# A change to a kernel

A Trainium2 kernel in raw Bass for eight cores. Each change is traced through the code before it is run; then its result is given, and at the end why.

## The reference

~~~python
import jax, jax.numpy as jnp
from jax import lax
import numpy as np
D_MODEL = 2048
BATCH = 8
SEQ = 2048
DEPTH = 4
CHUNK = 64
QBLK = 128
EPS = 1e-6
A_HEADS = 8
A_NOPE = 128
A_ROPE = 64
A_VDIM = 128
A_QLORA = 512
A_KVLORA = 256
ROPE_THETA = 10000.0
B_HEADS = 8
B_HDIM = 128
B_PREV = 8
B_BAND = (B_PREV + 1) * CHUNK
REL_CLIP = 128
SG_WIDTH = D_MODEL
SG_GROUPS = 8
SG_LEN = 128
A_WIDTH = A_HEADS * A_VDIM
B_WIDTH = B_HEADS * B_HDIM
AB_WIDTH = A_WIDTH + B_WIDTH
AB_IN = A_QLORA + A_KVLORA + A_ROPE + 3 * B_WIDTH + AB_WIDTH
N_EVEN = (DEPTH + 1) // 2
N_ODD = DEPTH // 2
kernel_name = "hybrid_mla_bandattn_gmlp_sandwich_adaln"
def rmsnorm(x, g):
    xf = x.astype(jnp.float32)
    y = xf * lax.rsqrt(jnp.mean(xf * xf, axis=-1, keepdims=True) + EPS)
    return y.astype(x.dtype) * g
def layernorm(x, g, b):
    xf = x.astype(jnp.float32)
    mu = jnp.mean(xf, axis=-1, keepdims=True)
    var = jnp.mean(jnp.square(xf - mu), axis=-1, keepdims=True)
    return ((xf - mu) * lax.rsqrt(var + EPS)).astype(x.dtype) * g + b
def rope(x, pos):
    half = x.shape[-1] // 2
    freqs = ROPE_THETA ** (-jnp.arange(half, dtype=jnp.float32) / half)
    ang = pos[:, None] * freqs[None, :]
    cos = jnp.cos(ang)[:, None, :].astype(x.dtype)
    sin = jnp.sin(ang)[:, None, :].astype(x.dtype)
    x1, x2 = x[..., :half], x[..., half:]
    return jnp.concatenate([x1 * cos - x2 * sin, x1 * sin + x2 * cos], axis=-1)
def chunk_causal_attention(q, k, v):
    bsz, s_len, h, dk = q.shape
    nb = s_len // QBLK
    scale = dk ** -0.5
    qb = q.reshape(bsz, nb, QBLK, h, dk).swapaxes(0, 1)
    kchunk = jnp.arange(s_len) // CHUNK
    def one(args):
        qi, i = args
        s = jnp.einsum('bqhd,bkhd->bhqk', qi, k, preferred_element_type=jnp.float32) * scale
        qchunk = (i * QBLK + jnp.arange(QBLK)) // CHUNK
        mask = kchunk[None, :] <= qchunk[:, None]
        p = jax.nn.softmax(jnp.where(mask, s, -jnp.inf), axis=-1)
        return jnp.einsum('bhqk,bkhd->bqhd', p.astype(v.dtype), v)
    o = lax.map(one, (qb, jnp.arange(nb)))
    return o.swapaxes(0, 1).reshape(bsz, s_len, h, v.shape[-1])
def chunk_band_attention(q, k, v, rel_table):
    bsz, s_len, h, d = q.shape
    nc = s_len // CHUNK
    scale = d ** -0.5
    pad = ((0, 0), (B_PREV * CHUNK, 0), (0, 0), (0, 0))
    kp = jnp.pad(k, pad)
    vp = jnp.pad(v, pad)
    rel = (B_PREV * CHUNK + jnp.arange(CHUNK))[:, None] - jnp.arange(B_BAND)[None, :]
    bias = rel_table[:, jnp.clip(rel, -REL_CLIP, REL_CLIP) + REL_CLIP].astype(jnp.float32)
    def one(i):
        qi = lax.dynamic_slice_in_dim(q, i * CHUNK, CHUNK, axis=1)
        kb = lax.dynamic_slice_in_dim(kp, i * CHUNK, B_BAND, axis=1)
        vb = lax.dynamic_slice_in_dim(vp, i * CHUNK, B_BAND, axis=1)
        s = jnp.einsum('bqhd,bkhd->bhqk', qi, kb, preferred_element_type=jnp.float32) * scale + bias[None]
        valid = (i - B_PREV) * CHUNK + jnp.arange(B_BAND) >= 0
        p = jax.nn.softmax(jnp.where(valid[None, None, None, :], s, -jnp.inf), axis=-1)
        return jnp.einsum('bhqk,bkhd->bqhd', p.astype(vb.dtype), vb)
    o = lax.map(one, jnp.arange(nc))
    return o.swapaxes(0, 1).reshape(bsz, s_len, h, d)
def mla_band_mixer(h, w_in, g_q, w_uq, g_kv, w_ukv, rel_table, w_out, pos):
    bsz, s_len, _ = h.shape
    z = h @ w_in
    o1 = A_QLORA
    o2 = o1 + A_KVLORA
    o3 = o2 + A_ROPE
    o4 = o3 + B_WIDTH
    o5 = o4 + B_WIDTH
    o6 = o5 + B_WIDTH
    cq, ckv, kr, bq, bk, bv, gate = jnp.split(z, [o1, o2, o3, o4, o5, o6], axis=-1)
    q = (rmsnorm(cq, g_q) @ w_uq).reshape(bsz, s_len, A_HEADS, A_NOPE + A_ROPE)
    q = jnp.concatenate([q[..., :A_NOPE], rope(q[..., A_NOPE:], pos)], axis=-1)
    kv = (rmsnorm(ckv, g_kv) @ w_ukv).reshape(bsz, s_len, A_HEADS, A_NOPE + A_VDIM)
    kr = rope(kr[:, :, None, :], pos)
    k = jnp.concatenate([kv[..., :A_NOPE], jnp.broadcast_to(kr, (bsz, s_len, A_HEADS, A_ROPE))], axis=-1)
    oa = chunk_causal_attention(q, k, kv[..., A_NOPE:]).reshape(bsz, s_len, A_WIDTH)
    shp = (bsz, s_len, B_HEADS, B_HDIM)
    ob = chunk_band_attention(bq.reshape(shp), bk.reshape(shp), bv.reshape(shp), rel_table)
    ob = ob.reshape(bsz, s_len, B_WIDTH)
    y = jnp.concatenate([oa, ob], axis=-1) * jax.nn.silu(gate)
    return y @ w_out
def spatial_gating_mixer(h, w_in, ln_g, ln_b, w_s, b_s, w_out):
    bsz, s_len, _ = h.shape
    u, v, gate = jnp.split(h @ w_in, 3, axis=-1)
    v = layernorm(v, ln_g, ln_b)
    n = s_len // SG_LEN
    dg = SG_WIDTH // SG_GROUPS
    v = v.reshape(bsz, n, SG_LEN, SG_GROUPS, dg)
    cpos = jnp.arange(SG_LEN) // CHUNK
    mask = cpos[None, :] <= cpos[:, None]
    ws = jnp.where(mask[None], w_s, jnp.zeros((), w_s.dtype))
    sv = jnp.einsum('gij,bnjgd->bnigd', ws, v) + b_s.T[:, :, None]
    y = u * sv.reshape(bsz, s_len, SG_WIDTH) * jax.nn.silu(gate)
    return y @ w_out
def setup_inputs(seed: int = 0) -> dict:
    key = jax.random.key(seed)
    ks = jax.random.split(key, 20)
    f32 = jnp.float32
    nrm = lambda k, shp, s: jax.random.normal(k, shp, f32) * s
    return {
        "x": nrm(ks[0], (BATCH, SEQ, D_MODEL), 1.0),
        "c": nrm(ks[1], (BATCH, D_MODEL), 1.0),
        "w_mod": nrm(ks[2], (DEPTH, D_MODEL, 3 * D_MODEL), 0.5 * D_MODEL ** -0.5),
        "b_mod": nrm(ks[3], (DEPTH, 3 * D_MODEL), 0.01),
        "g_pre": 1.0 + nrm(ks[4], (DEPTH, D_MODEL), 0.05),
        "g_post": 1.0 + nrm(ks[5], (DEPTH, D_MODEL), 0.05),
        "ab_w_in": nrm(ks[6], (N_EVEN, D_MODEL, AB_IN), D_MODEL ** -0.5),
        "a_g_q": 1.0 + nrm(ks[7], (N_EVEN, A_QLORA), 0.05),
        "a_w_uq": nrm(ks[8], (N_EVEN, A_QLORA, A_HEADS * (A_NOPE + A_ROPE)), A_QLORA ** -0.5),
        "a_g_kv": 1.0 + nrm(ks[9], (N_EVEN, A_KVLORA), 0.05),
        "a_w_ukv": nrm(ks[10], (N_EVEN, A_KVLORA, A_HEADS * (A_NOPE + A_VDIM)), A_KVLORA ** -0.5),
        "b_rel_bias": nrm(ks[11], (N_EVEN, B_HEADS, 2 * REL_CLIP + 1), 0.5),
        "ab_w_out": nrm(ks[12], (N_EVEN, AB_WIDTH, D_MODEL), AB_WIDTH ** -0.5),
        "sg_w_in": nrm(ks[13], (N_ODD, D_MODEL, 3 * SG_WIDTH), D_MODEL ** -0.5),
        "sg_ln_g": 1.0 + nrm(ks[14], (N_ODD, SG_WIDTH), 0.05),
        "sg_ln_b": nrm(ks[15], (N_ODD, SG_WIDTH), 0.01),
        "sg_w_s": nrm(ks[16], (N_ODD, SG_GROUPS, SG_LEN, SG_LEN), 0.5 * SG_LEN ** -0.5),
        "sg_b_s": 1.0 + nrm(ks[17], (N_ODD, SG_GROUPS, SG_LEN), 0.05),
        "sg_w_out": nrm(ks[18], (N_ODD, SG_WIDTH, D_MODEL), SG_WIDTH ** -0.5),
    }
def reference(x, c, w_mod, b_mod, g_pre, g_post, ab_w_in, a_g_q, a_w_uq, a_g_kv, a_w_ukv,
              b_rel_bias, ab_w_out, sg_w_in, sg_ln_g, sg_ln_b, sg_w_s, sg_b_s, sg_w_out):
    pos = jnp.arange(x.shape[1], dtype=jnp.float32)
    cs = jax.nn.silu(c)
    for l in range(DEPTH):
        mod = cs @ w_mod[l] + b_mod[l]
        shift, scale, gate = jnp.split(mod[:, None, :], 3, axis=-1)
        h = rmsnorm(x, g_pre[l]) * (1 + scale) + shift
        i = l // 2
        if l % 2 == 0:
            y = mla_band_mixer(h, ab_w_in[i], a_g_q[i], a_w_uq[i], a_g_kv[i], a_w_ukv[i],
                               b_rel_bias[i], ab_w_out[i], pos)
        else:
            y = spatial_gating_mixer(h, sg_w_in[i], sg_ln_g[i], sg_ln_b[i], sg_w_s[i],
                                     sg_b_s[i], sg_w_out[i])
        x = x + gate * rmsnorm(y, g_post[l])
    return x
~~~

## The kernel

This version passes the check below. Parts that the changes do not touch are left out, as marked.

~~~python
import numpy as np
from contextlib import ExitStack
import concourse.bass as bass
import concourse.mybir as mybir
from concourse.bass_utils import run_bass_kernel_spmd
F32 = mybir.dt.float32
BF16 = mybir.dt.bfloat16
AF = mybir.ActivationFunctionType
ALU = mybir.AluOpType
S = 2048
D = 2048
DEPTH = 4
# ... lines 13 to 34 left out
class Prog:
# ... lines 36 to 74 left out
    def op(self, eng, fn, r=(), w=(), wp=(), sig=True, dma=False):
# ... lines 76 to 81 left out
        if eng != "pe":
            xs = [t for t in (*r, *w, *wp) if t.psum]
# ... lines 84 to 96 left out
        else:
            xs = ()
# ... lines 99 to 174 left out
def build(depth=DEPTH):
    Tok.ALL = []
    nc = bass.Bass("TRN2", target_bir_lowering=False)
    def din(name, shape, dt=F32):
        return nc.dram_tensor(name, list(shape), dt, kind="ExternalInput").ap()
    def dscr(name, shape, dt):
        return nc.dram_tensor(name, list(shape), dt).ap()
    x_in = din("x", [S, D])
    ccol = din("ccol", [128, 16])
    w_mod = din("w_mod", [4, D, 6144])
    b_mod = din("b_mod", [4, 6144])
    g_pre = din("g_pre", [4, D])
    g_post = din("g_post", [4, D])
    ab_w_in = din("ab_w_in", [2, D, 5952])
# ... lines 189 to 204 left out
    XS = [dscr("XA", [S, D], F32), dscr("XB", [S, D], F32)]
    MODROW = dscr("MODROW", [4, 3, D], F32)
    VR = dscr("VR", [S, D], F32)
    es = ExitStack()
    with es:
        def sb(name, shape, dt):
            return es.enter_context(nc.sbuf_tensor(name, list(shape), dt))
        RG = [sb("RG0", [128, 32800], BF16), sb("RG1", [128, 32800], BF16)]
        G = [RG[r][:, 0:32768].rearrange("p (k t) -> p k t", t=2048) for r in range(2)]
        W = sb("W", [128, 16384], BF16)
        R = sb("R", [128, 11 * 2048 + 32], BF16)
        PS = es.enter_context(nc.psum_tensor("PS", [128, 4096], F32))
# ... lines 217 to 221 left out
        ccol_t = sb("ccol_t", [128, 16], F32)
        P = Prog(nc, es)
        GT = [[[Tok("G%d_%d_%d" % (r, k, t)) for t in range(16)] for k in range(16)] for r in range(2)]
# ... lines 225 to 228 left out
        PS_t = [Tok("PS%d" % i, psum=True) for i in range(8)]
        c_t = Tok("consts")
# ... lines 231 to 233 left out
        X_t = {id(XS[0]): [Tok("XA%d" % i) for i in range(16)], id(XS[1]): [Tok("XB%d" % i) for i in range(16)],
               id(out): [Tok("out%d" % i) for i in range(16)], id(x_in): [Tok("xin%d" % i) for i in range(16)]}
        MR_t = [[Tok("MR%d_%d" % (l, k)) for k in range(3)] for l in range(4)]
        VR_t = [Tok("VR%d" % i) for i in range(16)]
        def gt(r, ks, ts_):
            return [GT[r][k][t] for k in ks for t in ts_]
        T16 = range(16)
        def Rb(a, n):
            x = 32 if a >= 24 else 0
            assert a >= 24 or a + n <= 24
            return R[:, a * 512 + x:(a + n) * 512 + x]
        def Rf(a, n):
            return Rb(a, n).bitcast(F32)
        def RT(a, n):
            ks = []
            for k in range(a, a + n):
                if 16 <= k < 24:
                    ks += V_t[(k - 16) * 1024 // 1032:((k - 15) * 1024 - 1) // 1032 + 1]
                else:
                    ks.append(Rt[k])
            return list(dict.fromkeys(ks))
        def Wb(a, n):
            return W[:, a * 512:(a + n) * 512]
        def Wf(a, n):
            return Wb(a, n).bitcast(F32)
        def WT(a, n):
            return Wt[a:a + n]
        def bank(b):
            return PS[:, b * 512:(b + 1) * 512]
        def mm(o, lhsT, rhs, start, stop, r, w, sig, skip=False):
            if skip:
                P.op("pe", lambda e: e.matmul(o, lhsT, rhs, start=start, stop=stop, skip_group_check=True), r=r, w=w, sig=sig)
            else:
                P.op("pe", lambda e: e.matmul(o, lhsT, rhs, start=start, stop=stop), r=r, w=w, sig=sig)
        def act(o, i, func, r, w=(), wp=(), bias=None, scale=None, accum=None):
            kw = {}
            if bias is not None:
                kw["bias"] = bias
            if scale is not None:
                kw["scale"] = scale
            if accum is not None:
                kw["accum_out"] = accum
            P.op("act", lambda e: e.activation(out=o, in_=i, func=func, **kw), r=r, w=w, wp=wp)
        def ts(eng, o, i, s1, s2, op0, op1, r, w=(), wp=()):
# ... lines 278 to 281 left out
        def stt(eng, o, i0, sc, i1, op0, op1, r, w=(), wp=()):
            P.op(eng, lambda e: e.scalar_tensor_tensor(o, i0, sc, i1, op0, op1), r=r, w=w, wp=wp)
        def tt(eng, o, i0, i1, op, r, w=(), wp=()):
            P.op(eng, lambda e: e.tensor_tensor(o, i0, i1, op), r=r, w=w, wp=wp)
        def cp(eng, o, i, r, w=(), wp=()):
            P.op(eng, lambda e: e.tensor_copy(o, i), r=r, w=w, wp=wp)
        def recip(o, i, r, w=(), wp=()):
            P.op("dve", lambda e: e.reciprocal(o, i), r=r, w=w, wp=wp)
        def mset(eng, o, val, w=(), wp=()):
            P.op(eng, lambda e: e.memset(o, val), w=w, wp=wp)
        def dma(q, o, i, r=(), w=(), wp=()):
            P.op(q, lambda e: e.dma_start(out=o, in_=i), r=r, w=w, wp=wp, dma=True)
        def dmaT(o, i, r=(), w=(), wp=()):
            P.op("sp", lambda e: e.dma_start_transpose(out=o, in_=i), r=r, w=w, wp=wp, dma=True)
        rr = {"bank": 0, "st": 0}
        def nb():
            b = rr["bank"] % 8
            rr["bank"] += 1
            return b
# ... lines 301 to 304 left out
        def tile(t):
            return slice(t * 128, (t + 1) * 128)
        def rstd_of(c, s_, n, k=0):
            act(st[:, c + k + 1:c + k + 2], st[:, c + k:c + k + 1], AF.Sqrt, r=s_, w=s_, bias=EPS, scale=1.0 / n)
            recip(st[:, c + k + 2:c + k + 3], st[:, c + k + 1:c + k + 2], r=s_, w=s_)
            return st[:, c + k + 2:c + k + 3]
        def wload(view, src, toks):
            dma("pool", view, src.rearrange("(k p) c -> p k c", p=128), w=toks)
        def strip_rows(v):
            return v.rearrange("(j c) -> j c", c=512).unsqueeze(1).to_broadcast([4, 32, 512])
        def mod_load(l, k, s, buf, toks):
            wload(buf.rearrange("p (k c) -> p k c", c=2048), w_mod[l, s * 256:(s + 1) * 256, k * 2048:(k + 1) * 2048], toks)
        def mod_mm(l, k, s, buf, toks, b, gtile, gtoks):
            if gtile is None and s == 0:
                dma("sp", acc[:], strip_rows(b_mod[l, k * 2048:(k + 1) * 2048]), w=[acc_t])
            if gtile is not None and s == 3:
                dma("sp", gtile, strip_rows(b_mod[l, k * 2048:(k + 1) * 2048]), w=gtoks)
            bv = buf.rearrange("p (k c) -> p k c", c=2048)
            for q in range(2):
                kc = 2 * s + q
                for j in range(4):
                    mm(bank(b)[32 * j:32 * j + 32, :], csrep[:, kc * 32:kc * 32 + 32], bv[:, q, j * 512:(j + 1) * 512], q == 0, q == 1,
                       r=toks + [c_t], w=[PS_t[b]], sig=(q == 1))
            if gtile is not None and s == 0:
                cp("dve", acc[:], bank(b), r=[PS_t[b]], w=[acc_t])
            else:
                tt("dve", acc[:], acc[:], bank(b), ALU.add, r=[PS_t[b], acc_t], w=[acc_t])
            if gtile is not None and s == 5:
                tt("dve", acc[:], acc[:], gtile, ALU.add, r=[acc_t] + gtoks, w=[acc_t])
                if k:
                    dma("sp", gtile, strip_rows(g_pre[l] if k == 1 else g_post[l]), w=gtoks)
            if s == 7:
                res, rest = (acc[:], [acc_t]) if gtile is None else (gtile, gtoks)
                if k == 1:
                    stt("dve", gtile, acc[:], 1.0, gtile, ALU.add, ALU.mult, r=[acc_t] + gtoks, w=gtoks)
                elif k == 2:
                    tt("dve", gtile, acc[:], gtile, ALU.mult, r=[acc_t] + gtoks, w=gtoks)
                elif gtile is not None:
                    cp("dve", gtile, acc[:], r=[acc_t], w=gtoks)
                dma("sp", MODROW[l, k].rearrange("(j c) -> j c", c=512), res[0:128:32, :], r=rest, w=[MR_t[l][k]])
        def rep_row(v):
            return v.unsqueeze(0).to_broadcast([128, v.shape[0]])
        def consts():
            dma("sp", ccol_t[:], ccol[:, :], wp=[c_t])
            dma("sp", crep_t[:], crep[:, :], wp=[c_t])
            act(ccol_t[:], ccol_t[:], AF.Silu, r=[c_t], w=[c_t])
            cp("dve", csrep[:].rearrange("p (k c) -> p k c", c=32), ccol_t[:].unsqueeze(2).to_broadcast([128, 16, 32]), r=[c_t], w=[c_t])
        A_KB, B_KB = 8, 16
        HT_ = [("R", 40), ("W", 24)]
        def b3(v):
            return v.rearrange("p (a b) -> p a b", b=256)
        def xbuf(t, hx):
            k = (t + 2) % 3
            if k == 2:
                return b3(Wf(16, 8)), WT(16, 8)
            if hx is None:
                return b3(Rf(24 + 8 * k, 8)), RT(24 + 8 * k, 8)
            return G[hx][:, 8 * k:8 * k + 8, 1024:1536].bitcast(F32), gt(hx, range(8 * k, 8 * k + 8), range(8, 12))
        def htbuf(t):
            k, a = HT_[t % 2]
            return (Rb(a, 4), RT(a, 4)) if k == "R" else (Wb(a, 4), WT(a, 4))
        def load_ab(l):
            dma("sp", Rf(A_KB, 8), rep_row(MODROW[l, 1]), r=[MR_t[l][1]], w=RT(A_KB, 8))
            dma("sp", Rf(B_KB, 8), rep_row(MODROW[l, 0]), r=[MR_t[l][0]], w=RT(B_KB, 8))
        def h_scale(x, xt, ht, htt):
            c, s_ = newst()
# ... lines 371 to 378 stand in the diff
            def loadx(t):
                x, xt = xbuf(t, hx)
                dma("sp", x, b3(Xcur[tile(t), :]), r=[X_t[id(Xcur)][t]], w=xt)
            def chain_a(t):
                bs = 4 * (t % 2)
                ps = PS[:, bs * 512:(bs + 4) * 512]
                pt = PS_t[bs:bs + 4]
                x, xt = xbuf(t, hx)
                c, s_ = newst()
                act(G[yr][:, :, tile(t)], ps.rearrange("p (k c) -> p k c", c=128), AF.Square, r=pt, w=s_ + gt(yr, T16, [t]), accum=st[:, c:c + 1])
                rs = rstd_of(c, s_, D)
                stt("dve", ps, ps, rs, Rf(0, 8), ALU.mult, ALU.mult, r=s_ + RT(0, 8), w=pt)
                tt("dve", x, x, b3(ps), ALU.add, r=pt + xt, w=xt)
                dma("sp", b3(Xnext[tile(t), :]), x, r=xt, w=[X_t[id(Xnext)][t]])
            def chain_b(t):
                x, xt = xbuf(t, hx)
                ht, htt = htbuf(t)
                h_scale(x, xt, ht, htt)
                h_shift(x, xt, ht, htt, yr, t)
            loadx(0)
            dma("sp", Rf(0, 8), rep_row(MODROW[l, 2]), r=[MR_t[l][2]], w=RT(0, 8))
            loadx(1)
            loadx(2)
            if not last:
                load_ab(l + 1)
            for t in range(16):
                bs = 4 * (t % 2)
                for cg in corder:
                    for n in range(begun.get(cg, 0) if begun and t == 0 else 0, 16):
                        out_mm(yr, wout, t, cg, n, ym)
                chain_a(t)
                if last:
                    if t + 3 < 16:
                        loadx(t + 3)
                else:
                    if t >= 1:
                        chain_b(t - 1)
                        if t + 2 < 16:
                            loadx(t + 2)
            if not last:
                chain_b(15)
        def out_mm(yr, wout, t, cg, n, ym):
            b = 4 * (t % 2) + cg
            wv, wt = wout(cg, n)
            mm(bank(b), G[yr][:, ym[n], tile(t)], wv, n == 0, n == 15, r=[GT[yr][ym[n]][t]] + wt, w=[PS_t[b]], sig=(n == 15))
        YC = [0, 1, 2, 3, 4, 5, 6, 8, 9, 7, 10, 11, 12, 13, 14, 15]
        def load_lowrank_rows(i):
            dma("sp", Wf(28, 2), rep_row(a_g_q[i]), w=WT(28, 2))
            dma("sp", Wf(30, 1), rep_row(a_g_kv[i]), w=WT(30, 1))
        def load_lowrank_rest(i):
            wload(Wb(0, 10).rearrange("p (k c) -> p k c", c=320), ab_w_in[i, :, 512:832], WT(0, 10))
            for kc in range(4):
                dma("pool", Wb(12 + kc, 1).rearrange("p (h c) -> p h c", c=64),
                    a_w_uq[i, kc * 128:(kc + 1) * 128, :].rearrange("p (h c) -> p h c", c=192)[:, :, 128:192], w=WT(12 + kc, 1))
        def cq_tile(t, hr, yr, wcq, wcqt, late=None):
            b = nb()
            for kc in range(16):
                mm(bank(b), G[hr][:, kc, tile(t)], wcq[:, kc, :], kc == 0, kc == 15, r=[GT[hr][kc][t]] + wcqt(kc), w=[PS_t[b]], sig=(kc == 15))
            k = t % 6
            ch, q = 1 + k // 2, k % 2
            sg = G[yr][:, ch, q * 512:(q + 1) * 512]
            sgt = gt(yr, [ch], range(4 * q, 4 * q + 4))
# ... lines 441 to 443 left out
            stt("dve", sg, bank(b), rs, Wf(28, 2), ALU.mult, ALU.mult, r=[PS_t[b]] + s_ + WT(28, 2), w=sgt)
            def put():
                dmaT(G[yr][:, 12:16, tile(t)], sg, r=sgt, w=gt(yr, range(12, 16), [t]))
# ... lines 447 to 450 left out
        def ckv_pass(hr, yr):
            Y = G[yr]
            RC, RS = Rf(0, 4), Rf(4, 4)
            SG = (12, 14, 20, 22)
            def stage(t):
                a = SG[t % 4]
                return Rb(a, 2), RT(a, 2)
            for t in range(4):
                sv, svt = stage(t)
                mset("dve", sv[:, 832:960], 0.0, w=svt)
            def swap(v):
                return v[:, ::-1, :]
            def ckv(t):
                b = nb()
                for kc in range(16):
                    mm(bank(b)[:, 0:320], G[hr][:, kc, tile(t)], Wb(0, 10)[:, kc * 320:(kc + 1) * 320], kc == 0, kc == 15,
                       r=[GT[hr][kc][t]] + WT(0, 10), w=[PS_t[b]], sig=(kc == 15))
                sv, svt = stage(t)
                c, s_ = newst()
                tmp, tmt = Rf(36 + t % 2, 1), RT(36 + t % 2, 1)
# ... lines 471 to 474 left out
                tt("dve", tmp[:, 0:64], kr, RC[:, cs], ALU.mult, r=[PS_t[b]] + RT(0, 4), w=tmt)
                tt("dve", tmp[:, 64:128].rearrange("p (a c) -> p a c", c=32), swap(kr.rearrange("p (a c) -> p a c", c=32)),
                   RS[:, cs].rearrange("p (a c) -> p a c", c=32), ALU.mult, r=[PS_t[b]] + RT(4, 4), wp=tmt)
                stt("dve", sv[:, 512:768], bank(b)[:, 0:256], rs, Wf(30, 1), ALU.mult, ALU.mult, r=[PS_t[b]] + s_ + WT(30, 1), wp=svt)
                both = sv[:, 768:1024].rearrange("p (a c) -> p a c", c=64)[:, 0:4:3, :]
                tt("pool", both, tmp[:, 0:64].unsqueeze(1).to_broadcast([128, 2, 64]), tmp[:, 64:128].unsqueeze(1).to_broadcast([128, 2, 64]), ALU.add,
                   r=tmt, wp=svt)
            def qr(t):
                b = nb()
                for kc in range(4):
                    mm(bank(b), Y[:, 12 + kc, tile(t)], Wb(12 + kc, 1), kc == 0, kc == 3, r=[GT[yr][12 + kc][t]] + WT(12 + kc, 1), w=[PS_t[b]], sig=(kc == 3))
                sv, svt = stage(t)
                a1, a2 = 28 + 2 * (t % 2), 32 + 2 * (t % 2)
                m1, m1t, m2, m2t = Rf(a1, 2), RT(a1, 2), Rf(a2, 2), RT(a2, 2)
                cs = slice(t * 64, (t + 1) * 64)
                pv = bank(b).rearrange("p (h c) -> p h c", c=64)
                tt("dve", m1.rearrange("p (h c) -> p h c", c=64), pv, RC[:, cs].unsqueeze(1).to_broadcast([128, 8, 64]), ALU.mult,
                   r=[PS_t[b]] + RT(0, 4), w=m1t)
                pw = bank(b).rearrange("p (h a c) -> p h a c", a=2, c=32)[:, :, ::-1, :]
                tt("dve", m2.rearrange("p (h a c) -> p h a c", a=2, c=32), pw,
                   RS[:, cs].rearrange("p (a c) -> p a c", c=32).unsqueeze(1).to_broadcast([128, 8, 2, 32]), ALU.mult,
                   r=[PS_t[b]] + RT(4, 4), w=m2t)
                tt("pool", sv[:, 0:512], m1, m2, ALU.add, r=m1t + m2t, wp=svt)
                dmaT(Y[:, 4:12, tile(t)], sv, r=svt, w=gt(yr, range(4, 12), [t]))
# ... lines 499 to 501 left out
        def even_layer(i, l, hr, mods, lowrank, wout):
            yr = 1 - hr
            H, Y = G[hr], G[yr]
            w_in = ab_w_in[i]
            ROPE_C = [4, 5, 6, 7]
            yc = YC
            def ldg(n):
                a = 16 + 8 * (n % 2) if n < 8 else 16 + 4 * (n % 2)
                wload(Wb(a, 4).rearrange("p (k c) -> p k c", c=128), w_in[:, 3904 + n * 128:4032 + n * 128], WT(a, 4))
            def ldw(n):
                if n < 8:
                    a = 16 + 8 * (n % 2)
                    wload(Wb(a + 4, 1).rearrange("p (k c) -> p k c", c=128), a_w_uq[i, :, n * 192:n * 192 + 128], WT(a + 4, 1))
                    wload(Wb(a + 5, 1).rearrange("p (k c) -> p k c", c=256), a_w_ukv[i, :, n * 256:(n + 1) * 256], WT(a + 5, 1))
                else:
                    m, p = n - 8, n % 2
                    for a, c0 in ((4 * p, 832), (8 + 4 * p, 1856)):
                        wload(Wb(a, 4).rearrange("p (k c) -> p k c", c=128), w_in[:, c0 + m * 128:c0 + (m + 1) * 128], WT(a, 4))
            def ldv(p):
                wload(Wb(24, 8).rearrange("p (k c) -> p k c", c=256), w_in[:, 2880 + p * 256:2880 + (p + 1) * 256], WT(24, 8))
            def ldtb(m):
                a = 24 + 2 * (m % 2)
                v = Rf(a, 2)[:, 0:384]
                dma("sp", v, tb43[i, m], w=RT(a, 2))
                ts("dve", v, v, crep_t[:, i * 8 + m:i * 8 + m + 1], 128.0 ** 0.5, ALU.subtract, ALU.mult, r=RT(a, 2) + [c_t], w=RT(a, 2))
# ... lines 527 to 529 left out
            gate_done = set()
# ... lines 531 to 549 left out
            def evac(eng, o, b, cols, w):
                if eng == "act":
                    act(o, bank(b)[:, cols], AF.Copy, r=[PS_t[b]], w=w)
                else:
                    cp("dve", o, bank(b)[:, cols], r=[PS_t[b]], w=w)
# ... lines 555 to 570 left out
            def proj(nkc, wv, wt, rhs, tg, done):
                def one(kc):
                    def f(b, last):
                        rv, rt = rhs(kc, tg)
                        mm(bank(b), wv[:, kc, :], rv, kc == 0, last, r=wt + rt, w=[PS_t[b]], sig=last)
                    return f
                return group([(one(kc), 1.0) for kc in range(nkc)], done)
            def rhs_h(kc, tg):
                return H[:, kc, tg * 512:(tg + 1) * 512], gt(hr, [kc], range(4 * tg, 4 * tg + 4))
# ... lines 580 to 719 left out
            mq = list(mods)
# ... lines 721 to 724 left out
            def mbuf(k):
                if k < n_a:
                    a = 8 * (k % 2)
                    return Wb(a, 8), WT(a, 8)
                return RG[yr][:, 12 * 2048:14 * 2048], gt(yr, [12, 13], T16)
            def m_load():
                k = mstate["load"]
                mstate["load"] += 1
                buf, toks = mbuf(k)
                mod_load(*mq[k], buf, toks)
            def m_mm():
                k = mstate["mm"]
                mstate["mm"] += 1
                buf, toks = mbuf(k)
# ... lines 739 to 808 left out
            def pv_stage(x):
# ... lines 810 to 812 left out
                for j in range(c0 // 128, c1 // 128):
# ... lines 814 to 816 left out
                    mm(o, pt[:, j * 128:(j + 1) * 128], vv[:, kt, :], idx == 0 and j % 2 == 0, last, r=vt(kt) + ptt, w=[PS_t[b]],
                       sig=last or j == c1 // 128 - 1, skip=True)
# ... lines 819 to 841 left out
            def poll(n, hj):
# ... lines 843 to 849 left out
                elif len(mq) and 7 <= n <= 10:
                    third = n_head[n] // 3
# ... lines 852 to 916 left out
        def odd_layer(i, l, hr, mods, next_wcq):
# ... lines 918 to 926 left out
            raw = Rb(42, 2).rearrange("p (g j) -> p g j", j=128)
# ... lines 928 to 932 left out
            def tmpb():
                k = 2 * (tk["tmp"] % 3)
                tk["tmp"] += 1
                return Rf(k, 2), RT(k, 2)
            def setup(part):
                bsr, bsrt = Rf(8, 4), RT(8, 4)
                on, ont = Rb(24, 1)[:, 0:128], RT(24, 1)
                if part:
                    return setup2(bsr, bsrt, on, ont, part - 1)
                dma("sp", lng, lng_col[:, i * 16:(i + 1) * 16], w=lt)
                dma("sp", lnb, lnb_col[:, i * 16:(i + 1) * 16], wp=lt)
                dma("pool", raw, sg_w_s[i].rearrange("g i j -> i g j"), w=rawt)
                mset("dve", raw[0:64, :, 64:128], 0.0, wp=rawt)
                dmaT(wsT, Rb(42, 2), r=rawt, w=wst)
                dma("sp", bsr, rep_row(sg_b_s[i]), w=bsrt)
                mset("dve", on, 1.0, w=ont)
            def setup2(bsr, bsrt, on, ont, half):
                if True:
                    b = nb()
                    mm(bank(b), on, Rb(40, 2)[:, half * 512:(half + 1) * 512], True, True, r=ont + wst, w=[PS_t[b]], sig=True)
                    for j in range(8):
                        fc = half * 8 + j
                        g = fc // 2
                        stt("dve", E[:, fc, :], bank(b)[:, (g % 4) * 128:(g % 4 + 1) * 128], lnb[:, fc:fc + 1], bsr[:, g * 128:(g + 1) * 128],
                            ALU.mult, ALU.add, r=[PS_t[b]] + lt + bsrt, wp=Et)
            bank_st = [Tok("bst%d" % t) for t in range(16)]
            def v_tile(cg, t):
                b = nb()
                a = 16 * (cg % 2)
                wv = Wb(a, 16).rearrange("p (k c) -> p k c", c=512)
                for kc in range(16):
                    mm(bank(b), H[:, kc, tile(t)], wv[:, kc, :], kc == 0, kc == 15, r=gt(hr, [kc], [t]) + WT(a, 16), w=[PS_t[b]], sig=(kc == 15))
                s_, stt_ = tmpb()
                act(s_, bank(b), AF.Copy, r=[PS_t[b]], w=stt_)
                dma("sp", VR[tile(t), cg * 512:(cg + 1) * 512], s_, r=stt_, wp=[VR_t[t]])
                o = BST[:, t * 24 + cg * 6:t * 24 + cg * 6 + 6]
                P.op("dve", lambda e: e.bn_stats(o, bank(b)), r=[PS_t[b]], wp=[bank_st[t]])
                if cg == 3:
# ... lines 971 to 974 left out
                    act(st[:, c + 2:c + 3], st[:, c + 1:c + 2], AF.Sqrt, r=q_, w=q_, bias=EPS, scale=1.0)
                    recip(st2[:, 2 * t:2 * t + 1], st[:, c + 2:c + 3], r=q_, w=[st2_t[t]])
                    stt("dve", st2[:, 2 * t + 1:2 * t + 2], st[:, c:c + 1], -1.0, st2[:, 2 * t:2 * t + 1], ALU.mult, ALU.mult,
                        r=q_ + [st2_t[t]], w=[st2_t[t]])
            def v_load(t):
                a = 8 + 8 * (t % 2)
                dma("sp", Rf(a, 8), VR[tile(t), :], r=[VR_t[t]], w=RT(a, 8))
            def v_norm(t):
                a = 8 + 8 * (t % 2)
                va = 24 + 4 * (t % 2)
                act(Rb(va, 4), Rf(a, 8), AF.Identity, r=RT(a, 8) + [st2_t[t]], w=RT(va, 4), bias=st2[:, 2 * t + 1:2 * t + 2], scale=st2[:, 2 * t:2 * t + 1])
            ug_done = set()
            sv_done = set()
            def mix(t):
                va = 24 + 4 * (t % 2)
                for q in range(4):
                    b = nb()
                    for j in range(4):
                        fc = 4 * q + j
                        mm(bank(b)[:, j * 128:(j + 1) * 128], Rb(va, 4)[:, fc * 128:(fc + 1) * 128], wsT[:, fc // 2, :], True, True,
                           r=RT(va, 4) + wst, w=[PS_t[b]], sig=(j == 3))
# ... lines 996 to 998 left out
                    for fc in fcs:
                        j = fc - 4 * q
                        src = bank(b)[:, j * 128:(j + 1) * 128]
                        if fc in late:
                            if tmp is None:
                                tmp, tmt = tmpb()
                            stt("dve", tmp[:, j * 128:(j + 1) * 128], src, lng[:, fc:fc + 1], E[:, fc, :], ALU.mult, ALU.add,
                                r=[PS_t[b]] + lt + Et, wp=tmt)
                        else:
                            stt("dve", Y[:, fc, tile(t)], src, lng[:, fc:fc + 1], E[:, fc, :], ALU.mult, ALU.add,
                                r=[PS_t[b]] + lt + Et, w=gt(yr, [fc], [t]))
                    if late:
                        j0, j1 = late[0] - 4 * q, late[-1] - 4 * q + 1
                        yv = Y[:, 4 * q + j0:4 * q + j1, tile(t)]
                        yt = gt(yr, late, [t])
                        tt("pool", yv, tmp[:, j0 * 128:j1 * 128].rearrange("p (c t) -> p c t", t=128), yv, ALU.mult, r=tmt + yt, w=yt)
                sv_done.add(t)
            def pair_views(pr):
                a = 16 * (pr % 2)
                return (Wb(a, 8).rearrange("p (k c) -> p k c", c=256), WT(a, 8), Wb(a + 8, 8).rearrange("p (k c) -> p k c", c=256), WT(a + 8, 8))
            def pair_load(pr):
                u, ut, g, gtt = pair_views(pr)
                wload(u, w_in[:, pr * 256:(pr + 1) * 256], ut)
                wload(g, w_in[:, 4096 + pr * 256:4096 + (pr + 1) * 256], gtt)
            def unit(fc, tg):
# ... lines 1024 to 1026 left out
                bg = nb()
                bu = nb()
                for b, wv, wt in ((bg, g, gtt), (bu, u, ut)):
                    for kc in range(16):
                        mm(bank(b), wv[:, kc, cs], H[:, kc, rs], kc == 0, kc == 15, r=gt(hr, [kc], range(4 * tg, 4 * tg + 4)) + wt, w=[PS_t[b]], sig=(kc == 15))
# ... lines 1032 to 1035 left out
                if nd:
                    yv = Y[:, fc, tg * 512:tg * 512 + nd * 128]
                    yt = gt(yr, [fc], range(4 * tg, 4 * tg + nd))
                    tt("pool", sg[:, 0:nd * 128], sg[:, 0:nd * 128], yv, ALU.mult, r=sgt + yt, w=sgt)
                tt("dve", Y[:, fc, rs], bank(bu), sg, ALU.mult, r=[PS_t[bu]] + sgt, w=gt(yr, [fc], ts_))
                ug_done.add((fc, tg))
            mq = list(mods)
            state = {"load": 0, "mm": 0, "mix": 0, "vl": 0, "vn": 0}
            per = [2, 2, 2, 2, 2, 2, 2, 2, 3, 3, 2, 0]
            def next_weights(p):
                if p + 1 < 4:
                    wv_load(i, p + 1)
                elif p + 1 < 12:
# ... lines 1049 to 1051 left out
            def m_load(p):
# ... lines 1053 to 1056 left out
                state.setdefault("buf", []).append(a)
                mod_load(*mq[k], Wb(a, 8), WT(a, 8))
            def m_mm():
                k = state["mm"]
                state["mm"] += 1
                a = state["buf"].pop(0)
                mod_mm(*mq[k], Wb(a, 8), WT(a, 8), nb(), Rf(42, 2), RT(42, 2))
            SETUP = [(0, 6), (1, 2), (1, 5)]
            for p in range(12):
                nm = per[p] if mq else 0
# ... lines 1067 to 1073 left out
                for s in range(steps):
# ... lines 1075 to 1084 left out
                        if (p, s) in SETUP:
                            setup(SETUP.index((p, s)))
                        if p == 3:
                            if s == 2:
                                v_load(0)
                                v_load(1)
                            if s >= 7 and s % 2 == 1:
                                v_norm((s - 7) // 2)
                                v_load((s - 7) // 2 + 2)
                                if s >= 9:
                                    mix((s - 9) // 2)
                                    state["mix"] += 1
                    else:
                        pr = p - 4
                        if p == 9 and s == 7:
                            wload(Rb(24, 16).rearrange("p (k c) -> p k c", c=512), sg_w_out[i, :, 1024:1536], RT(24, 16))
                        if pr < 7:
                            unit(2 * pr + s // 4, s % 4)
                        else:
                            unit(2 * pr + s % 2, s // 2)
                            if s == 0:
                                wload(Wb(0, 16).rearrange("p (k c) -> p k c", c=512), sg_w_out[i, :, 1536:2048], WT(0, 16))
                            if s % 2 == 1:
                                tg = s // 2
                                if tg < 2:
                                    wload(H[:, :, tg * 512:(tg + 1) * 512], sg_w_out[i, :, tg * 512:(tg + 1) * 512], gt(hr, T16, range(4 * tg, 4 * tg + 4)))
                                elif tg == 3 and next_wcq is not None:
                                    next_wcq(hr)
                        if state["mix"] < 16:
                            t = state["mix"]
                            if t + 1 < 16:
                                v_norm(t + 1)
                                if t + 3 < 16:
                                    v_load(t + 3)
                            mix(t)
                            state["mix"] += 1
                while todo:
                    m_mm()
                    todo -= 1
                    if todo == 0 and p < 11:
                        next_weights(p)
# ... lines 1126 to 1131 stand in the diff
                xs[t] = (b3(RG[yr][:, k * 4096:(k + 1) * 4096].bitcast(F32)), gt(yr, [2 * k, 2 * k + 1], T16))
            mq = [(0, k, s) for k in (1, 0) for s in range(8)]
# ... lines 1134 to 1176 stand in the diff
            dma("sp", Rf(4, 4), ropes[:, :], w=RT(4, 4))
        def whole():
            startup()
            Xcur = x_in
            hr = 0
            for l in range(depth):
                yr = 1 - hr
                i = l // 2
                last = l + 1 == depth
                Xnext = out if last else XS[(l + 1) % 2]
                if l % 2 == 0:
                    mods = []
                    if l == 0:
                        mods += [(0, 2, s) for s in range(8)]
                    if not last:
                        mods += [(l + 1, k, s) for k in (1, 2, 0) for s in range(8)]
                    elif mods:
                        mods += [(0, 0, s) for s in range(8)]
                    if l:
                        late = []
                        for t in range(16):
                            cq_tile(t, hr, yr, G[yr][:, :, 1536:2048], lambda kc: gt(yr, [kc], range(12, 16)), late)
                        for f in late:
                            f()
                        dma("sp", Rf(0, 4), ropec[:, :], w=RT(0, 4))
                        dma("sp", Rf(4, 4), ropes[:, :], w=RT(4, 4))
                    def wo(cg, n):
                        return G[hr][:, n, cg * 512:(cg + 1) * 512], gt(hr, [n], range(4 * cg, 4 * cg + 4))
                    begun = even_layer(i, l, hr, mods, lambda: ckv_pass(hr, yr), wo)
                    if not last:
                        wv_load(i, 0)
                    boundary(l, yr, YC, wo, (0, 1, 2, 3), Xcur, Xnext, last, begun)
                else:
                    mods = [] if last else [(l + 1, k, s) for k in (1, 0, 2) for s in range(8)]
                    nw = None
                    if not last:
                        def nw(r):
                            wload(G[r][:, :, 1536:2048], ab_w_in[i + 1, :, 0:512], gt(r, T16, range(12, 16)))
                    odd_layer(i, l, hr, mods, nw)
                    if not last:
                        load_lowrank_rows(i + 1)
                    def wo(cg, n):
                        if cg < 2:
                            return G[hr][:, n, cg * 512:(cg + 1) * 512], gt(hr, [n], range(4 * cg, 4 * cg + 4))
                        if cg == 2:
                            return Rb(24 + n, 1), RT(24 + n, 1)
                        return Wb(n, 1), WT(n, 1)
                    boundary(l, yr, range(16), wo, (3, 2, 0, 1), Xcur, Xnext, last, odd=True)
                    if not last:
                        load_lowrank_rest(i + 1)
                hr = yr
# ... lines 1228 to 1230 left out
        for t in X_t[id(out)]:
            _merge(fin_, t.w)
        P.stream["sp"].append((fin_, None, None))
        with nc.Block() as block:
            @block.tensor
            def _(e):
                P.emit("pe", e)
            @block.scalar
            def _(e):
                P.emit("act", e)
            @block.vector
            def _(e):
                P.emit("dve", e)
            @block.gpsimd
            def _(e):
                P.emit("pool", e)
            @block.sync
            def _(e):
                P.emit("sp", e)
        build.stats = {e: len(s) for e, s in P.stream.items()}
    return nc
def _host_inputs(inputs, b):
# ... lines 1253 to 1276 left out
    d = {
        "x": x, "ccol": col(c),
        "w_mod": inputs["w_mod"], "b_mod": inputs["b_mod"],
        "g_pre": inputs["g_pre"], "g_post": inputs["g_post"],
        "ab_w_in": inputs["ab_w_in"], "a_g_q": inputs["a_g_q"], "a_w_uq": inputs["a_w_uq"],
# ... lines 1282 to 1289 left out
def kernel(**inputs):
# ... lines 1291 to 1304 left out
    res = run_bass_kernel_spmd(nc, in_maps, core_ids=list(range(8)))
    return np.stack([np.asarray(r["out"]) for r in res.results], axis=0).astype(np.float32)
~~~

## The check

Each version is built for the chip and then run in the instruction-level simulator with its race detector on. The run must end, and the outputs must be finite and agree with the reference within bounds. A version can fail by a data race, a semaphore race, a deadlock, NaN or inf, wrong values, a read of memory that it has not written, or a refusal by the build. The simulator fills memory that was never written with NaN and refuses most reads of bytes that still belong to an earlier tile.

## Change 1, to the kernel above

~~~diff
--- before.py
+++ after.py
@@ -371,8 +371,8 @@
             act(b3(ht), x, AF.Square, r=xt, w=s_ + htt, accum=st[:, c:c + 1])
             rs = rstd_of(c, s_, D)
             stt("dve", x, x, rs, b3(Rf(A_KB, 8)), ALU.mult, ALU.mult, r=xt + s_ + RT(A_KB, 8), w=xt)
-        def h_shift(x, xt, ht, htt, hr, t):
-            tt("dve", b3(ht), x, b3(Rf(B_KB, 8)), ALU.add, r=xt + RT(B_KB, 8), w=htt)
+        def h_shift(x, xt, ht, htt, hr, t, eng="dve"):
+            tt(eng, b3(ht), x, b3(Rf(B_KB, 8)), ALU.add, r=xt + RT(B_KB, 8), w=htt)
             dmaT(G[hr][:, :, tile(t)], ht, r=htt, w=gt(hr, T16, [t]))
         def boundary(l, yr, ym, wout, corder, Xcur, Xnext, last, begun=None, odd=False):
             hx = 1 - yr if odd else None
@@ -1126,6 +1126,14 @@
         def startup():
             hr, yr = 0, 1
             consts()
+            csb = Wb(24, 4).rearrange("p (k c) -> p k c", c=128)
+            cp("dve", csb, ccol_t[:].unsqueeze(2).to_broadcast([128, 16, 128]), r=[c_t], w=WT(24, 4))
+            one = Rf(0, 1)[0:1, 0:128]
+            mset("dve", one, 1.0, w=RT(0, 1))
+            bias = Wf(0, 16)[0:1, :]
+            dma("sp", bias, b_mod[0:1, 0:4096], w=WT(0, 16))
+            A, B = Rf(A_KB, 8), Rf(B_KB, 8)
+            dma("sp", B, rep_row(g_pre[0]), w=RT(B_KB, 8))
             xs = {}
             for t in range(16):
                 k = (6, 7, 0, 1)[t] if t < 4 else 2 + t % 4
@@ -1134,43 +1142,63 @@
             def mbuf(k):
                 j = k % 8
                 return RG[hr][:, j * 4096:(j + 1) * 4096], gt(hr, [2 * j, 2 * j + 1], T16)
-            def loadx(t):
+            def loadx(t, after=()):
                 x, xt = xs[t]
-                dma("sp", x, b3(x_in[tile(t), :]), r=[X_t[id(x_in)][t]], w=xt)
+                dma("sp", x, b3(x_in[tile(t), :]), r=[X_t[id(x_in)][t]] + list(after), w=xt)
+            def rows(k):
+                _, third, s = mq[k]
+                buf, toks = mbuf(k)
+                bs = 0 if third else 4
+                bv = buf.rearrange("p (k c) -> p k c", c=2048)
+                if s == 0:
+                    for j in range(4):
+                        mm(bank(bs + j), one, bias[:, third * 2048 + j * 512:third * 2048 + (j + 1) * 512], True, False,
+                           r=RT(0, 1) + WT(0, 16), w=[PS_t[bs + j]], sig=(j == 3))
+                for q in range(2):
+                    for j in range(4):
+                        mm(bank(bs + j), csb[:, 2 * s + q, :], bv[:, q, j * 512:(j + 1) * 512], False, s == 7 and q == 1,
+                           r=toks + WT(24, 4), w=[PS_t[bs + j]], sig=(q == 1 and j == 3))
             for k in range(8):
                 mod_load(*mq[k], *mbuf(k))
-            for t in range(8):
+            NP = 6
+            for t in range(NP):
                 loadx(t)
             load_lowrank_rows(0)
+            WCQ = Rb(28, 16).rearrange("p (k c) -> p k c", c=512)
+            junk, jt = Rb(4, 4), RT(4, 4)
+            def scale(t):
+                x, xt = xs[t]
+                h_scale(x, xt, junk, jt)
             for k in range(16):
-                mod_mm(*mq[k], *mbuf(k), nb(), Wf(24, 2), WT(24, 2))
+                rows(k)
                 if k == 7:
-                    dma("sp", Rf(A_KB, 8), rep_row(MODROW[0, 1]), r=[MR_t[0][1]], w=RT(A_KB, 8))
+                    stt("dve", A, PS[:, 0:2048], 1.0, B, ALU.add, ALU.mult, r=PS_t[0:4] + RT(B_KB, 8), w=RT(A_KB, 8))
                 if k + 8 < 16:
                     mod_load(*mq[k + 8], *mbuf(k + 8))
-            WCQ = Rb(28, 16).rearrange("p (k c) -> p k c", c=512)
-            wload(WCQ, ab_w_in[0, :, 0:512], RT(28, 16))
-            dma("sp", Rf(B_KB, 8), rep_row(MODROW[0, 0]), r=[MR_t[0][0]], w=RT(B_KB, 8))
-            load_lowrank_rest(0)
+                if k == 3:
+                    wload(WCQ, ab_w_in[0, :, 0:512], RT(28, 16))
+            for t in range(NP):
+                scale(t)
             HTS = [(Rb(24, 4), RT(24, 4)), (Wb(16, 4), WT(16, 4)), (Wb(20, 4), WT(20, 4))]
-            sc = set()
-            def scale(t):
-                if t in sc:
-                    return
-                sc.add(t)
-                x, xt = xs[t]
-                ht, htt = HTS[t % 3]
-                h_scale(x, xt, ht, htt)
-            for t in range(8):
-                scale(t)
+            after = mbuf(14)[1][:1]
+            for t in range(NP, 8):
+                loadx(t, after)
             for t in range(19):
                 if t < 16:
                     x, xt = xs[t]
                     ht, htt = HTS[t % 3]
-                    scale(t)
-                    h_shift(x, xt, ht, htt, hr, t)
+                    if t == 0:
+                        tt("dve", b3(ht), x, b3(PS[:, 2048:4096]), ALU.add, r=xt + PS_t[4:8], w=htt)
+                        dmaT(G[hr][:, :, tile(t)], ht, r=htt, w=gt(hr, T16, [t]))
+                        act(B, PS[:, 2048:4096], AF.Copy, r=PS_t[4:8], w=RT(B_KB, 8))
+                    else:
+                        h_shift(x, xt, ht, htt, hr, t, "pool" if t % 3 else "dve")
+                    if t + 4 >= NP and t + 4 < 16:
+                        scale(t + 4)
                     if 4 <= t < 12:
                         loadx(t + 4)
+                    if t == 5:
+                        load_lowrank_rest(0)
                 if t >= 3:
                     cq_tile(t - 3, hr, yr, WCQ, lambda kc: RT(28 + kc, 1))
             dma("sp", Rf(0, 4), ropec[:, :], w=RT(0, 4))
~~~

### Trace

1. The diff, hunk by hunk.
- `h_shift` gains `eng="dve"`, so the shift add may go to another engine.
- `startup` adds `csb` in W slots 24-27, `one` in R slot 0, `bias` in W slots 0-15, and `g_pre[0]` into `B` (R slots 16-23). It also names `A` (R slots 8-15).
- `loadx` gains `after`. `rows(k)` accumulates into banks 0-3 (third 1) or 4-7 (third 0) and replaces `mod_mm`, `acc` and the `MODROW[0, 0..1]` round trip.
- `NP = 6` tiles are loaded early, then tiles 6 and 7 behind `after`. The scratch output `junk` is R slots 4-7. The `sc` set is gone.
- The 19-trip loop takes tile 0's shift from PSUM, copies the shift to `B`, runs two of three shifts on pool, and calls `scale(t + 4)` and then `loadx(t + 4)`. `load_lowrank_rest(0)` moves to t == 5.

2. Are the new operand shapes consistent? `Wb(24, 4)` is 4*512 = 2048 bf16, viewed as 16 x 128. `Wf(0, 16)` is 8192 bf16, or 4096 fp32, and the DMA fills `[0:1, :]` with 4096 values. `Rf(0, 1)` has 256 fp32, of which `[0:1, 0:128]` is set to 1.0. The bias matmul has K = 1, M = 128, N = 512 with both operands fp32. Every partition read has been written. W slots 0-15, 24-27 and 28-30 are disjoint.

3. Does `rows` compute the intended thirds? `mq` gives third 1 for k = 0..7 and third 0 for k = 8..15.
- At k = 0, the bias columns 2048..4095 open banks 0-3 with start True. Then 16 products per bank follow, and the last, at s == 7 and q == 1, has stop True.
- At k = 8, the bias columns 0..2047 open banks 4-7.
- Third 1 is scale and third 0 is shift in the reference's split. `csb[:, 2 * s + q, :]` matches rows s*256 + q*128.
- Each bank holds one group, so no start clears another group's bits; the Trainium skill, on PSUM, makes that clearing one bank by the written quadrants.

4. Is `A` right, and is `B` free in time? After k == 7, `A = (PS[0:2048] + 1) * B` with `B` = g_pre. This has one PSUM input and one SBUF input, which is legal for VectorE. Its tokens are `PS_t[0:4]` and `RT(B_KB, 8)`. Next comes `B`'s overwrite, `act(B, PS[:, 2048:4096], AF.Copy, ..., w=RT(B_KB, 8))`, which names the same tokens as that read. `MODROW[0, 0]` and `[0, 1]` lose their writers, but their startup readers are removed too, and `boundary(0, ...)` reads thirds 2 of layer 0 and 0, 1 of layer 1.

5. Could VectorE and ScalarE collide on banks 4-7? At t == 0 the `tt` and the `act` both read them. Both list `PS_t[4:8]`, and `op` collects `xs = [t for t in (*r, *w, *wp) if t.psum]` for non-PE engines. What it does with `xs` is in left-out lines, so this is not settled from print. `cq_tile(0)` first takes bank 0 at t == 3, and `A` read bank 0 under `PS_t`.

6. Is the pool shift legal? `x`, `B` and `ht` are all in SBUF, so GpSimd touches no PSUM. Tiles 1, 2, 4, 5 go to pool and 3, 6 to dve. The following `dmaT` reads `htt`, and the next writer of that buffer lists `htt` in `w`. The h buffers are R 24-27, W 16-19 and W 20-23, disjoint from `WCQ` (R 28-43) and `csb`.

7. Can the queues block each other? `after` is `GT[hr][12][0]`, written last by `mod_load(*mq[14], ...)`, which is issued after `rows(6)`. `rows(6)` needs only earlier loads and the sp bias DMA that precedes the wait. Nothing before it waits on tiles 6 or 7. `load_lowrank_rest(0)` at t == 5 overwrites W 0-9 and 12-15 under `WT`, after the bias readers. No cycle appears.

8. Which bytes does each x tile use? From `k = (6, 7, 0, 1)[t] if t < 4 else 2 + t % 4`, tiles 0..3 take slots 6, 7, 0, 1. Tiles 4..7 take 2, 3, 4, 5, tiles 8..11 take 2..5 again, and so do 12..15. Hence `xs[8]` and `xs[4]` are the same region.

9. Does every tile get scaled after its load and before its shift? The early loops load and then scale tiles 0..5. Trip t = 0 adds from PSUM, and `t + 4 >= NP` is false. Trip t = 2 calls `scale(6)`, and tile 6 was loaded before the loop. Trip t = 3 calls `scale(7)`, likewise loaded.

10. Trip t = 4. `h_shift(4)` reads slot 2. Then `scale(t + 4)` is `scale(8)`, acting on slot 2, which still holds tile 4. Only after it comes `if 4 <= t < 12: loadx(t + 4)`, which is `loadx(8)` and overwrites slot 2 with raw input rows. No later call scales tile 8: trip 8 calls `h_shift(8)` directly and then `scale(12)`. The removed code called `scale(t)` just before `h_shift`, which covered this case.

11. Middle and last trips. At t = 8, `h_shift` writes raw x + shift into `ht`, then `scale(12)` spoils the spent tile 8 and `loadx(12)` replaces it. At t = 11, `scale(15)` precedes `loadx(15)`. At t = 12, `t + 4` is 16 and neither call is made. So tiles 8..15, rows 1024..2047, enter layer 0 without rstd, g_pre or 1 + scale.

12. Is that a race, a stale read or only a value error? `h_scale` lists `xt` in `r` and `w`, `loadx` lists it in `w`, and `h_shift` reads it, so the accesses carry the same tokens in program order. The spent bytes are written and finite, and G region tokens have no tile lifetime here. Double scaling of a spent tile stays finite.

13. How large is the error? The raw x has unit variance, so the missing rstd matters little, but 1 + scale is lost. With w_mod at 0.5 * D**-0.5 and silu(c) of rms about 0.6, scale has a spread near 0.3. Half the rows of layer 0's h are off by about 30 percent, which feeds queries, keys, values and gates. The post-norm does not undo a per-column factor, and three layers follow.

14. Weighing. The order of `scale(t + 4)` before `loadx(t + 4)` is certain on every schedule and leaves eight tiles unnormalised. The unseen `xs` handling is only a possibility, since the ordering appears to be recorded by tokens. The forecast is finite but wrong outputs.

Verdict before the run: it gives wrong values (chance of passing: 3 in 100).

### Result

The version gave wrong values.

~~~text
output 0 (8, 2048, 2048): relative error 6.779e-02 (under 2e-2 is asked for); farthest at (5, 1468, 1528): -0.41019290685653687 for 1.0546468496322632
~~~

## Trying a fix

Step 10 found this fault, and step 11 extends it to tiles 8 to 15. The farthest element, row 1468 of batch 5, lies in tile 11; 6.779e-02 against 2e-2 fits the lost normalisation. The repair must place each late `scale` between its own load and shift.

~~~diff
--- before.py
+++ after.py
@@ -1194,6 +1194,6 @@
                     else:
                         h_shift(x, xt, ht, htt, hr, t, "pool" if t % 3 else "dve")
-                    if t + 4 >= NP and t + 4 < 16:
-                        scale(t + 4)
+                    if t + 2 >= NP and t + 2 < 16:
+                        scale(t + 2)
                     if 4 <= t < 12:
                         loadx(t + 4)
~~~

Trips 4 to 13 now scale tiles 6 to 15 once each. Tile 8 is loaded at trip 4, scaled at 6 and shifted at 8; tile 15 at 11, 13 and 15. Tiles 6 and 7 load before the loop. The same tokens order the accesses, and no new buffer is used. The left-out bodies of `newst` and `cq_tile` leave a small risk, as does a numerical fault hidden by the first. Chance of passing: 92 in 100.

The patched version passed the check.

The passing run confirms the cause and bears the forecast out; the patched version was not run on a chip. The patch cures the fault: tiles 8 to 15 are scaled on their loaded rows. It gives up two of the four trips of lead that the change gave `scale`. Putting `loadx(t + 4)` before `scale(t + 4)` would also restore the order, but that variant was not run.

## Why change 1 failed

The rule comes from the code: in a reused slot, a tile's `scale` must follow that tile's own load and precede its shift. Token order cannot supply this, because it keeps the order in which the program issues the accesses. Before the change, the call of `scale(t)` directly before `h_shift` protected these lines. A chip executing the failing order would compute the same wrong values (not run).

The trace in hindsight. The forecast before the run was right. Step 10 decided it, with steps 8 and 11 giving the slots and the range of tiles. Step 4 says the copy into `B` "names the same tokens" as the read that made `A`; the copy names `PS_t[4:8]`, the read `PS_t[0:4]`, and only `RT(B_KB, 8)` is shared. Step 7 says `rows(6)` "needs only earlier loads and the sp bias DMA"; it also needs `csb`, which VectorE writes from `ccol_t`. Neither changes the outcome. Step 5 rested on left-out lines of `op`; the message names no bank conflict, and the patched version keeps those two reads and passes.

To carry over. When a change moves a per-tile step some trips ahead in a loop that recycles buffers, write out for each tile the trip of its load, its transformation and its use, and check that they come in that order, going by the order of the statements where two of them fall in one trip.
